# A change to a kernel

A Trainium2 kernel in Tile for eight cores. Each change is traced through the code before it is run; then its result is given, and at the end why.

## The inputs

From the reference program:

~~~python
D_MODEL = 1024
BATCH = 1
SEQ = 512
DEPTH = 1
GRID_W = 64
CTX_LEN = 256
D_INNER = 2 * D_MODEL
HEAD_DIM = 64
N_HEADS = D_INNER // HEAD_DIM
N_GROUPS = 8
HPG = N_HEADS // N_GROUPS
D_STATE = 128
SSM_CONV = 4
SSM_PAD = (2, 1)
CHUNK = 128
D_CONF = D_MODEL
CONF_KERNEL = 31
CONF_PAD = (CONF_KERNEL // 2, CONF_KERNEL // 2)
EPS = 1e-6
GN = N_GROUPS * D_STATE
X_END = D_INNER
B_END = X_END + GN
C_END = B_END + GN
DT_END = C_END + 2 * N_HEADS
Z_END = DT_END + D_INNER
GLU_END = Z_END + 2 * D_CONF
CG_END = GLU_END + D_CONF
IN_COLS = CG_END + 2 * D_MODEL
kernel_name = 'hybrid_ssd_conformer_prefix_block'
_first_inputs = setup_float32
_narrow_inputs = setup_float32
~~~

The reference program's inputs, by name, type and shape, before any split over the cores:

~~~text
x: bfloat16 [1, 512, 1024]
c: bfloat16 [1, 1024]
ctx: bfloat16 [1, 256, 1024]
c_ctx: bfloat16 [1024]
w_mod: bfloat16 [1, 1024, 3072]
b_mod: bfloat16 [1, 3072]
norm_w: bfloat16 [1, 1024]
w_in: bfloat16 [1, 1024, 11328]
ssm_conv_w: bfloat16 [1, 4, 4096]
ssm_conv_b: bfloat16 [1, 4096]
dt_bias: bfloat16 [1, 2, 32]
a_log: bfloat16 [1, 2, 32]
d_skip: bfloat16 [1, 32]
ssm_norm_w: bfloat16 [1, 2048]
w_out_ssm: bfloat16 [1, 2048, 1024]
conf_conv_w: bfloat16 [1, 31, 1024]
conf_conv_b: bfloat16 [1, 1024]
conf_ln_w: bfloat16 [1, 1024]
conf_ln_b: bfloat16 [1, 1024]
w_out_conf: bfloat16 [1, 1024, 1024]
w_out: bfloat16 [1, 1024, 1024]
final_norm_w: bfloat16 [1024]
~~~

## The kernel

This version passes the check below.

~~~python
from contextlib import ExitStack
import concourse.bass as bass
import concourse.tile as tile
from concourse import mybir
BF = mybir.dt.bfloat16
F32 = mybir.dt.float32
AF = mybir.ActivationFunctionType
ALU = mybir.AluOpType
SH = ("core_a", "core_b", "hbm")
GROUPS = [list(range(8))]
EPS = 1e-6
def input_shard_spec():
    return {
        "dt_bias": (None, None, SH),
        "a_log": (None, None, SH),
        "d_skip": (None, SH),
        "ssm_norm_w": (None, SH),
        "conf_conv_w": (None, None, SH),
        "conf_conv_b": (None, SH),
        "conf_ln_w": (None, SH),
        "conf_ln_b": (None, SH),
    }
def kernel(tc, ins, outs):
    nc = tc.nc
    V, S, G, T = nc.vector, nc.scalar, nc.gpsimd, nc.tensor
    out = outs[0]
    NS = mybir.DependencyInfo(mybir.DependencyClass.NoSync, mybir.DependencyReason.DATA)
    SY = mybir.DependencyInfo(mybir.DependencyClass.Sync, mybir.DependencyReason.DATA)
    with ExitStack() as st:
        sb = st.enter_context(tc.sbuf_pool(name="sb", bufs=1))
        wk = st.enter_context(tc.sbuf_pool(name="wk", bufs=2))
        dp = st.enter_context(tc.tile_pool(name="dp", bufs=1, space=bass.MemoryType.DRAM))
        psA = st.enter_context(tc.psum_pool(name="psA", bufs=8))
        st.enter_context(tc.manual_schedule())
        def bank(shape, dt=F32):
            return psA.tile(shape, dt, name="pa", tag="a")
        act_set = S.preload_act_table_set
        act = S.activation
        modall = sb.tile([128, 8, 4], F32, name="modall")
        gr = sb.tile([128, 8, 128], BF, name="gr")
        stall = sb.tile([128, 8, 24], F32, name="stall")
        tgA = [sb.tile([128, 8, 64], BF, name=f"tgA{b}") for b in range(2)]
        uA = sb.tile([128, 8, 64], BF, name="uA")
        ynA = [sb.tile([128, 8, 64], BF, name=f"ynA{h}") for h in range(2)]
        fall = [sb.tile([128, 8, 256], BF, name=f"fall{h}") for h in range(2)]
        shared = [modall, gr, stall, *tgA, uA, *ynA, *fall]
        cc = st.enter_context(tc.collective(replica_groups=GROUPS, shared_outs=[t[:] for t in shared], sems=len(shared)))
        sems = list(cc.sems)
        ALL = dict(repeat="R p f -> S p R f")
        SCAT = dict(rearrange="R p S f -> S p R f")
        def send(dst, src, mode):
            sem = sems.pop(0)
            cc.remote_dma_broadcast_einops(dst[:], src, remote_sem=sem, **mode)
            cc.wait_inc(sem, 16, acquire=[dst[:]])
        PR = sb.tile([16, 128], BF, name="PR")
        PR2 = sb.tile([32, 128], BF, name="PR2")
        S.dma_start(out=PR[0:8, :], in_=ins["c"][0].rearrange("(k p) -> k p", p=128))
        S.dma_start(out=PR[8:16, :], in_=ins["c_ctx"][:].rearrange("(k p) -> k p", p=128))
        xb = sb.tile([128, 6, 1024], BF, name="xb", tag="tX")
        xt, ct = xb[:, 0:4, :], xb[:, 4:6, :]
        def xload(t, eng=nc.sync):
            eng.dma_start(out=xt[:, t, :], in_=ins["x"][0][t * 128:(t + 1) * 128, :])
        xload(0)
        xload(1, S)
        act_set("natural_log_exp_and_others")
        psync = nc.sync.partition_id()
        wmv = ins["w_mod"][0].rearrange("(k p) c -> p k c", p=128)
        wmod = sb.tile([128, 8, 256], BF, name="wmod", tag="tM")
        wmg = sb.tile([128, 8, 128], BF, name="wmg")
        nc.sync.dma_start(out=wmod[:], in_=wmv[:, :, bass.ds(psync * 256, 256)])
        xload(2)
        xload(3)
        wv = ins["w_in"][0].rearrange("(k p) c -> p k c", p=128)
        wx = sb.tile([128, 8, 256], BF, name="wx", tag="tWX")
        wxv = wv[:, :, bass.ds(psync * 256, 256)]
        nc.sync.dma_start(out=wx[:, 0:4], in_=wxv[:, 0:4])
        ident = sb.tile([128, 128], BF, name="ident")
        G.memset(ident[:], 0.0)
        G.affine_select(out=ident[:], in_=ident[:], compare_op=ALU.not_equal, fill=1.0, base=0,
                        pattern=[[-1, 128]], channel_multiplier=1)
        G.dma_start(out=PR2[0:8, :], in_=ins["norm_w"][0].rearrange("(k p) -> k p", p=128))
        G.dma_start(out=PR2[8:32, :], in_=ins["b_mod"][0].rearrange("(k p) -> k p", p=128))
        ppool = nc.gpsimd.partition_id()
        P2 = sb.tile([64, 128], BF, name="P2")
        G.dma_start(out=P2[0:31, :], in_=ins["conf_conv_w"][0])
        G.dma_start(out=P2[31:32, :], in_=ins["conf_conv_b"][:, :])
        G.dma_start(out=P2[32:33, :], in_=ins["conf_ln_w"][:, :])
        G.dma_start(out=P2[33:34, :], in_=ins["conf_ln_b"][:, :])
        G.dma_start(out=P2[34:36, :], in_=ins["ssm_norm_w"][0].rearrange("(k p) -> k p", p=128))
        CWr = sb.tile([8, 512], BF, name="CWr")
        cw = ins["ssm_conv_w"][0]
        cb = ins["ssm_conv_b"]
        ones = sb.tile([128, 128], BF, name="ones")
        onesf = sb.tile([128, 128], F32, name="onesf")
        eps = sb.tile([128, 1], F32, name="eps")
        V.memset(eps[:], EPS)
        V.memset(ones[:], 1.0)
        V.memset(onesf[:], 1.0)
        inv256 = sb.tile([128, 128], BF, name="inv256")
        V.memset(inv256[:], 1.0 / 256)
        mhalf = sb.tile([128, 8], F32, name="mhalf")
        V.memset(mhalf[:], -0.5)
        RP = sb.tile([128, 2, 4, 776], BF, name="RP", tag="tRP")
        for lo, hi in ((0, 2), (514, 518), (774, 776)):
            V.memset(RP[:, :, :, lo:hi], 0.0)
        pvec = nc.vector.partition_id()
        PC = sb.tile([128, 36], F32, name="PC")
        wcol = sb.tile([128, 4, 8], BF, name="wcol")
        Up = sb.tile([128, 760], BF, name="Up", tag="tUP")
        V.memset(Up[:], 0.0)
        V.memset(wcol[96:128, :, 7:8], 0.0)
        def tri(name, dt, cm, step, op):
            m = sb.tile([128, 128], dt, name=name)
            G.affine_select(out=m[:], in_=(onesf if dt == F32 else ones)[:], compare_op=op, fill=0.0, base=0,
                            pattern=[[step, 128]], channel_multiplier=cm)
            return m
        pr_ps = bank([128, 128], BF)
        T.transpose(pr_ps[:, 0:16], PR[0:16, :], ident[0:16, 0:16])
        md_ps = bank([128, 2, 2])
        mod1 = sb.tile([128, 2, 2], F32, name="mod1")
        ms = sb.tile([128, 12], F32, name="ms")
        rstd = sb.tile([128, 6], F32, name="rstd")
        xn = sb.tile([128, 6, 1024], BF, name="xn", tag="tN")
        hT = sb.tile([128, 8, 768], BF, name="hT", tag="tH")
        def sumsq(eng, src, dst):
            n = src.shape[-1]
            jk = wk.tile([128, 1024], BF, name="jk")
            if eng == 0:
                act(jk[:, 0:n], src, AF.Square, scale=1.0 / 32, accum_out=dst)
            else:
                V.scalar_tensor_tensor(out=jk[:, 0:n], in0=src, scalar=1.0 / 1024, in1=src, op0=ALU.mult, op1=ALU.mult,
                                       accum_out=dst)
        def rms_sum(i, src, eng):
            if eng == 2:
                sumsq(0, src[:, 0:512], ms[:, i:i + 1])
                sumsq(1, src[:, 512:1024], ms[:, 6 + i:7 + i])
                V.tensor_tensor(out=ms[:, i:i + 1], in0=ms[:, i:i + 1], in1=ms[:, 6 + i:7 + i], op=ALU.add)
            else:
                sumsq(eng, src, ms[:, i:i + 1])
        def rms_halves(i):
            sumsq(0, xt[:, i, 0:512], ms[:, i:i + 1])
            sumsq(1, xt[:, i, 512:1024], ms[:, 6 + i:7 + i])
        def rms_add(i):
            V.tensor_tensor(out=ms[:, i:i + 1], in0=ms[:, i:i + 1], in1=ms[:, 6 + i:7 + i], op=ALU.add)
        def rms_rstd(i):
            act(rstd[:, i:i + 1], ms[:, i:i + 1], AF.Ln, bias=eps[:])
            act(rstd[:, i:i + 1], rstd[:, i:i + 1], AF.Exp, scale=-0.5)
        def rms_apply(i, src):
            V.tensor_scalar(out=xn[:, i, :], in0=src, scalar1=rstd[:, i:i + 1], scalar2=None, op0=ALU.mult)
        Ax = sb.tile([128, 2, 8], F32, name="Ax")
        Sx = sb.tile([128, 2, 8], F32, name="Sx")
        def modulate(dst, src, j, k, eng):
            if eng == 0:
                act(dst, src, AF.Identity, bias=Sx[:, j, k:k + 1], scale=Ax[:, j, k:k + 1])
            else:
                V.tensor_scalar(out=dst, in0=src, scalar1=Ax[:, j, k:k + 1], scalar2=Sx[:, j, k:k + 1],
                                op0=ALU.mult, op1=ALU.add)
        xps = [[bank([128, 4, 256], BF) for _ in range(2)] for _ in range(2)]
        def xtrans(i):
            for k in range(8):
                T.transpose(xps[i // 2][k // 4][:, k % 4, 128 * (i % 2):128 * (i % 2) + 128], xn[:, i, 128 * k:128 * k + 128], ident[:])
        PRT = sb.tile([128, 32], F32, name="PRT")
        rms_sum(0, xt[:, 0, :], 2)
        cT = sb.tile([128, 16], F32, name="cT")
        ce = sb.tile([128, 16], F32, name="ce")
        act(ce[:], pr_ps[:, 0:16], AF.Exp, scale=-1.0)
        V.tensor_copy(cT[:], pr_ps[:, 0:16])
        V.tensor_scalar(out=ce[:], in0=ce[:], scalar1=1.0, scalar2=None, op0=ALU.add)
        V.reciprocal(ce[:], ce[:])
        sc = sb.tile([128, 2, 8], BF, name="sc")
        V.tensor_tensor(out=sc[:].rearrange("p a b -> p (a b)"), in0=ce[:], in1=cT[:], op=ALU.mult)
        rms_sum(1, xt[:, 1, :], 2)
        rms_rstd(0)
        T.transpose(pr_ps[:, 16:48], PR2[:], ident[0:32, 0:32])
        for b in range(2):
            for k in range(8):
                T.matmul(md_ps[:, b, :], lhsT=wmod[:, k, 128 * b:128 * b + 128], rhs=sc[:, :, k], start=(k == 0), stop=(k == 7))
        rms_apply(0, xt[:, 0, :])
        V.tensor_copy(PRT[:], pr_ps[:, 16:48])
        V.tensor_scalar(out=PRT[:, 16:24], in0=PRT[:, 16:24], scalar1=1.0, scalar2=None, op0=ALU.add)
        i_mod1 = V.tensor_copy(mod1[:], md_ps[:])
        send(modall, mod1[:].rearrange("p a b -> p (a b)"), ALL)
        G.dma_start(out=CWr[0:4, 0:256], in_=cw[:, bass.ds(ppool * 256, 256)])
        G.dma_start(out=CWr[4:5, 0:256], in_=cb[:, bass.ds(ppool * 256, 256)])
        for j in range(2):
            G.dma_start(out=CWr[0:4, 256 + 128 * j:384 + 128 * j], in_=cw[:, bass.ds(ppool * 128 + 2048 + 1024 * j, 128)])
            G.dma_start(out=CWr[4:5, 256 + 128 * j:384 + 128 * j], in_=cb[:, bass.ds(ppool * 128 + 2048 + 1024 * j, 128)])
        xtrans(0)
        mview = modall[:].rearrange("p r (b t) -> p t r b", t=2)
        def mod_coef(j):
            V.tensor_tensor(out=Ax[:, j, :], in0=mview[:, j, 4:8], in1=PRT[:, 16:24], op=ALU.add)
            V.tensor_tensor(out=Sx[:, j, :], in0=mview[:, j, 0:4], in1=PRT[:, 8:16], op=ALU.add)
            V.tensor_tensor(out=Ax[:, j, :], in0=Ax[:, j, :], in1=PRT[:, 0:8], op=ALU.mult)
        rms_rstd(1)
        rms_apply(1, xt[:, 1, :])
        xtrans(1)
        rms_halves(2)
        rms_halves(3)
        rms_add(2)
        rms_rstd(2)
        rms_add(3)
        rms_rstd(3)
        rms_apply(2, xt[:, 2, :])
        xtrans(2)
        def mod_half(h, k, eng):
            modulate(hT[:, k, 256 * h:256 * h + 256], xps[h][k // 4][:, k % 4, :], 0, k, eng)
        mod_coef(0)
        KS = (0, 4, 1, 5, 2, 6, 3, 7)
        for k in range(4):
            mod_half(0, k, 1)
            mod_half(0, 4 + k, 0)
            if k == 1:
                rms_apply(3, xt[:, 3, :])
                xtrans(3)
        for k in range(4):
            mod_half(1, k, 1)
            mod_half(1, 4 + k, 0)
        def wload(name, base, mul, n):
            w = sb.tile([128, 8, n], BF, name=name, tag="t" + name.upper())
            src = wv[:, :, bass.ds(psync * mul + base, n)] if mul else wv[:, :, base:base + n]
            return w, nc.sync.dma_start(out=w[:], in_=src)
        gated = [nc.sync.dma_start(out=wx[:, 4:8], in_=wxv[:, 4:8])]
        wq = [sb.tile([128, 2, 8, 128], BF, name=f"wq{i}", tag=f"tQ{i}") for i in range(2)]
        wgb, wga, wB, wC = (wq[i][:, j] for i in range(2) for j in range(2))
        def qload(w, base):
            gated.append(nc.sync.dma_start(out=w, in_=wv[:, :, bass.ds(psync * 128 + base, 128)]))
        wdt, g = wload("wdt", 4096, 0, 64)
        gated.append(g)
        qload(wgb, 7232)
        for t in range(2):
            gated.append(nc.sync.dma_start(out=ct[:, t, :], in_=ins["ctx"][0][t * 128:(t + 1) * 128, :]))
        small = sb.tile([128, 20], BF, name="small")
        gated.append(nc.sync.dma_start(out=small[:, 0:8], in_=ins["dt_bias"][0].rearrange("a b -> (a b)").partition_broadcast(128)))
        gated.append(nc.sync.dma_start(out=small[:, 8:16], in_=ins["a_log"][0].rearrange("a b -> (a b)").partition_broadcast(128)))
        qload(wga, 6208)
        qload(wB, 2048)
        qload(wC, 3072)
        wcg, g = wload("wcg", 8256, 128, 128)
        gated.append(g)
        for g in gated:
            tc.add_manual_dep(g.ins, i_mod1.ins.name, SY, reason="weights behind the modulation exchange")
        nc.sync.dma_start(out=wmg[:], in_=wmv[:, :, bass.ds(psync * 128 + 2048, 128)])
        wz, _ = wload("wz", 4160, 256, 256)
        wgt, _ = wload("wgt", 9280, 256, 256)
        Qf = tri("Qf", BF, -1, 1, ALU.is_ge)
        Qb = tri("Qb", BF, 1, -1, ALU.is_ge)
        Pf = tri("Pf", BF, 1, -1, ALU.is_gt)
        Pb = tri("Pb", BF, -1, 1, ALU.is_gt)
        Qff = tri("Qff", F32, -1, 1, ALU.is_ge)
        Qbf = tri("Qbf", F32, 1, -1, ALU.is_ge)
        G.dma_start(out=small[:, 16:20], in_=ins["d_skip"][0].partition_broadcast(128))
        bmr = sb.tile([128, 128], BF, name="bmr")
        G.dma_start(out=bmr[:], in_=ins["b_mod"][0][bass.ds(ppool * 128 + 2048, 128)].partition_broadcast(128))
        def own(ap):
            return ap.rearrange("p (s h t) -> p h s t", h=2, t=32)
        def toks(p):
            return p[:].rearrange("p (h s t) -> p h s t", h=2, t=32)
        def dt_mm(c):
            for k in range(8):
                T.matmul(dt_ps[:, c, :], lhsT=hT[:, k, 128 * c:128 * c + 128], rhs=wdt[:, k, :], start=(k == 0), stop=(k == 7))
        def pack(b0, b1, lo, hi):
            for u in range(2):
                p0, q0 = 64 * u, 64 - 64 * u
                nc.sync.dma_start(out=RP[q0:q0 + 64, u, b0:b1, lo:hi - 1], in_=RP[p0:p0 + 64, u, b0:b1, lo + 1:hi])
        def fill(b, lo, p):
            n = p.shape[-1]
            S.copy(RP[0:64, 0, b, lo:lo + n], p[0:64, :])
            V.tensor_copy(RP[64:128, 1, b, lo:lo + n], p[64:128, :])
        def proj(w, col, tok0, n):
            p = bank([128, n])
            for k in range(8):
                T.matmul(p[:], lhsT=w[:, k, col:col + 128], rhs=hT[:, k, tok0:tok0 + n], start=(k == 0), stop=(k == 7))
            return p
        dts = sb.tile([128, 6, 8], F32, name="dts")
        da = sb.tile([128, 6, 8], F32, name="da")
        dtr = sb.tile([128, 6, 8], F32, name="dtr")
        sp = sb.tile([128, 6, 8], F32, name="sp")
        aneg = sb.tile([128, 8], F32, name="aneg")
        def dt_chain(lo, n):
            r = dtr[:, lo:lo + n, :]
            s_ = sp[:, lo:lo + n, :]
            V.tensor_tensor(out=r.rearrange("p c (d r) -> p c d r", d=2),
                            in0=dt_ps[:, lo:lo + n, :].rearrange("p c (d h) -> p c d h", d=2)[:, :, :, bass.ds(pvec * 4, 4)],
                            in1=small[:, 0:8].rearrange("p (d r) -> p d r", d=2).unsqueeze(1).broadcast_to([128, n, 2, 4]), op=ALU.add)
            act(s_, r, AF.Abs)
            act(s_, s_, AF.Exp, scale=-1.0)
            act(s_, s_, AF.Ln, bias=1.0)
        def dt_finish(lo, n):
            r = dtr[:, lo:lo + n, :]
            s_ = sp[:, lo:lo + n, :]
            V.scalar_tensor_tensor(out=dts[:, lo:lo + n, :], in0=r, scalar=0.0, in1=s_, op0=ALU.max, op1=ALU.add)
            V.scalar_tensor_tensor(out=da[:, lo:lo + n, :], in0=dts[:, lo:lo + n, :], scalar=-1.0,
                                   in1=aneg[:].unsqueeze(1).broadcast_to([128, n, 8]), op0=ALU.mult, op1=ALU.mult)
        blocks = ((wx, 0), (wx, 128), (wB, 0), (wC, 0))
        dgc = sb.tile([128, 2, 4, 2, 64], BF, name="dgc", tag="tDG")
        QD = sb.tile([128, 4, 2, 4, 128], BF, name="QD", tag="tGm")
        def qd(c, d):
            for r in range(4):
                if d == 0:
                    V.tensor_scalar(out=QD[:, c, 0, r, :], in0=Qf[:], scalar1=da[:, c, r:r + 1], scalar2=None, op0=ALU.mult)
                else:
                    G.tensor_scalar(out=QD[:, c, 1, r, :], in0=Qb[:], scalar1=da[:, c, 4 + r:5 + r], scalar2=1.0, op0=ALU.mult, op1=ALU.mult)
        px = [bank([128, 512]) for _ in range(2)]
        for h in range(2):
            for i, k in enumerate(KS):
                for b in range(2):
                    T.matmul(px[b][:, 256 * h:256 * h + 256], lhsT=wx[:, k, 128 * b:128 * b + 128], rhs=hT[:, k, 256 * h:256 * h + 256],
                             start=(i == 0), stop=(i == 7))
        dt_ps = bank([128, 6, 64])
        for c in range(4):
            dt_mm(c)
        mod_coef(1)
        rms_sum(4, ct[:, 0, :], 0)
        rms_sum(5, ct[:, 1, :], 1)
        act(aneg[:], small[:, 8:16], AF.Exp)
        rms_rstd(4)
        rms_rstd(5)
        for i in range(4, 6):
            rms_apply(i, ct[:, i - 4, :])
        for b in range(2):
            fill(b, 2, px[b])
        pack(0, 2, 0, 516)
        dt_chain(0, 4)
        dt_finish(0, 4)
        for c in range(4):
            qd(c, 1)
        p2_ps = bank([128, 64], BF)
        T.transpose(p2_ps[:, 0:36], P2[0:36, :], ident[0:36, 0:36])
        V.tensor_copy(PC[:], p2_ps[:, 0:36])
        qd(0, 0)
        cps = [bank([128, 4, 256], BF) for _ in range(2)]
        for i in range(2):
            for k in range(8):
                T.transpose(cps[k // 4][:, k % 4, 128 * i:128 * i + 128], xn[:, 4 + i, 128 * k:128 * k + 128], ident[:])
        for k in range(8):
            modulate(hT[:, k, 512:768], cps[k // 4][:, k % 4, :], 1, k, k // 4)
        qd(1, 0)
        pb = proj(wgb, 0, 0, 512)
        sg_ = sb.tile([128, 512], F32, name="sg_", tag="tSG")
        act(sg_[:], pb[:], AF.Abs)
        act(sg_[:], sg_[:], AF.Exp, scale=-1.0)
        act(sg_[:], sg_[:], AF.Ln, bias=1.0)
        V.scalar_tensor_tensor(out=sg_[:], in0=pb[:], scalar=0.0, in1=sg_[:], op0=ALU.min, op1=ALU.subtract)
        act(sg_[:], sg_[:], AF.Exp)
        qd(2, 0)
        pa = proj(wga, 0, 0, 512)
        V.tensor_tensor(out=Up[:, 0:752].rearrange("p (a b) -> p a b", b=94)[:, :, 15:79], in0=pa[:].rearrange("p (a b) -> p a b", b=64),
                        in1=sg_[:].rearrange("p (a b) -> p a b", b=64), op=ALU.mult)
        qd(3, 0)
        R = sb.tile([128, 4, 752], BF, name="R", tag="tR")
        Ud = dp.tile([128, 760], BF, name="Ud")
        nc.sync.dma_start(out=Ud[:], in_=Up[:])
        woc = sb.tile([128, 8, 1024], BF, name="woc")
        wocv = ins["w_out_conf"][0].rearrange("(k p) c -> p k c", p=128)
        nc.sync.dma_start(out=woc[:, 0:2], in_=wocv[:, 0:2])
        for q in range(4):
            nc.sync.dma_start(out=R[32 * q:32 * q + 32], in_=Ud[:, q:q + 752].rearrange("(j c) x -> c j x", j=4))
        CWT = sb.tile([128, 4, 5], F32, name="CWT")
        cw_ps = bank([128, 4, 16], BF)
        for b in range(4):
            T.transpose(cw_ps[:, b, 0:5], CWr[0:5, 128 * b:128 * b + 128], ident[0:5, 0:5])
        S.copy(CWT[:], cw_ps[:, :, 0:5])
        p = proj(wB, 0, 0, 512)
        fill(2, 2, p)
        for c in range(4, 6):
            dt_mm(c)
        dt_chain(4, 2)
        p = proj(wC, 0, 0, 512)
        dt_finish(4, 2)
        fill(3, 2, p)
        pack(2, 4, 0, 516)
        for k in (2, 4):
            nc.sync.dma_start(out=woc[:, k:k + 2], in_=wocv[:, k:k + 2])
        I4 = sb.tile([128, 32], BF, name="I4")
        G.tensor_tensor(out=I4[:], in0=ident[:, 0:32], in1=ident[:, 32:64], op=ALU.add)
        for q in range(2, 4):
            G.tensor_tensor(out=I4[:], in0=I4[:], in1=ident[:, 32 * q:32 * q + 32], op=ALU.add)
        for q in range(4):
            n = 8 if q < 3 else 7
            for j in range(4):
                G.tensor_copy(wcol[32 * q:32 * q + 32, j, 0:n], PC[32 * j:32 * j + 32, q:31:4])
        WD = sb.tile([128, 32, 32], BF, name="WD")
        G.tensor_tensor(out=WD[:], in0=wcol[:].rearrange("p j m -> p (j m)").unsqueeze(2).broadcast_to([128, 32, 32]),
                        in1=I4[:].unsqueeze(1).broadcast_to([128, 32, 32]), op=ALU.mult)
        I2 = sb.tile([128, 64], BF, name="I2")
        G.tensor_tensor(out=I2[:], in0=ident[:, 0:64], in1=ident[:, 64:128], op=ALU.add)
        CWP = sb.tile([128, 2, 4, 2], F32, name="CWP")
        G.tensor_copy(CWP[0:64, 0], CWT[0:64, :, 0:4:2])
        G.tensor_copy(CWP[64:128, 0], CWT[0:64, :, 1:4:2])
        G.tensor_copy(CWP[0:64, 1], CWT[64:128, :, 1:4:2])
        G.tensor_copy(CWP[64:128, 1], CWT[64:128, :, 0:4:2])
        for b in (2, 3, 0, 1):
            for u in range(2):
                for j in range(2):
                    G.tensor_scalar(out=dgc[:, u, b, j, :], in0=I2[:], scalar1=CWP[:, u, b, j:j + 1], scalar2=1.0, op0=ALU.mult, op1=ALU.mult)
        scb = sb.tile([128, 8, 128], BF, name="scb")
        G.tensor_copy(scb[:], sc[:, 0, :].unsqueeze(2).broadcast_to([128, 8, 128]))
        G.tensor_scalar(out=bmr[:], in0=bmr[:], scalar1=0.5, scalar2=1.0, op0=ALU.mult, op1=ALU.mult)
        dskc = sb.tile([128, 2], F32, name="dskc")
        for h in range(2):
            G.tensor_copy(dskc[64 * h:64 * h + 64, :], small[64 * h:64 * h + 64, 16 + h:20:2])
        dgs = sb.tile([128, 2, 128], BF, name="dgs")
        for b in range(2):
            G.tensor_scalar(out=dgs[:, b, :], in0=ident[:], scalar1=dskc[:, b:b + 1], scalar2=1.0, op0=ALU.mult, op1=ALU.mult)
        M4 = sb.tile([128, 128], F32, name="M4")
        G.tensor_copy(M4[:].rearrange("p (a b) -> p a b", b=32), I4[:].unsqueeze(1).broadcast_to([128, 4, 32]))
        E = sb.tile([128, 4, 512], BF, name="E", tag="tM")
        def seg(c):
            sg = bank([128, 512])
            T.matmul(sg[:], lhsT=Pf[:], rhs=QD[:, c, 0].rearrange("p r l -> p (r l)"), start=True, stop=False)
            T.matmul(sg[:], lhsT=Pb[:], rhs=QD[:, c, 1].rearrange("p r l -> p (r l)"), start=False, stop=True)
            act(E[:, c, :], sg[:], AF.Exp)
        seg(0)
        seg(1)
        for b, (w, col) in enumerate(blocks[:3]):
            p = proj(w, col, 512, 256)
            fill(b, 518, p)
            if b == 0:
                seg(2)
        pack(0, 3, 516, 776)
        wo = sb.tile([128, 8, 1024], BF, name="wo", tag="tX")
        wov = ins["w_out"][0].rearrange("(k p) c -> p k c", p=128)
        wosv = ins["w_out_ssm"][0].rearrange("(k p) c -> p k c", p=128)
        nc.sync.dma_start(out=woc[:, 6:8], in_=wocv[:, 6:8])
        cs = bank([128, 2, 6, 8])
        T.matmul(cs[:, 0], lhsT=onesf[:], rhs=da[:], start=True, stop=True)
        T.matmul(cs[:, 1, :, 0:4], lhsT=Qff[:], rhs=da[:, :, 0:4], start=True, stop=True)
        T.matmul(cs[:, 1, :, 4:8], lhsT=Qbf[:], rhs=da[:, :, 4:8], start=True, stop=True)
        dec = sb.tile([128, 2, 6, 8], F32, name="dec")
        act(dec[:].rearrange("p x a b -> p (x a b)"), cs[:].rearrange("p x a b -> p (x a b)"), AF.Exp)
        csb = sb.tile([128, 2, 6, 8], F32, name="csb")
        V.tensor_copy(csb[:], cs[:])
        we = sb.tile([128, 6, 8], F32, name="we")
        V.tensor_tensor(out=we[:], in0=csb[:, 0], in1=csb[:, 1], op=ALU.subtract)
        V.tensor_tensor(out=we[:, 4, 0:4], in0=we[:, 4, 0:4], in1=csb[:, 0, 5, 0:4], op=ALU.add)
        V.tensor_tensor(out=we[:, 5, 4:8], in0=we[:, 5, 4:8], in1=csb[:, 0, 4, 4:8], op=ALU.add)
        seg(3)
        act(we[:].rearrange("p a b -> p (a b)"), we[:].rearrange("p a b -> p (a b)"), AF.Exp)
        V.tensor_tensor(out=we[:], in0=we[:], in1=dts[:], op=ALU.mult)
        cf = bank([128, 8, 64])
        for m in range(8):
            for j in range(4):
                T.matmul(cf[32 * j:32 * j + 32], lhsT=WD[:, 8 * j + m, :],
                         rhs=R[:, j, :].rearrange("p (a b) -> p a b", b=94)[:, :, 4 * m:4 * m + 64],
                         start=(m == 0), stop=(m == 7), skip_group_check=True)
        uc = sb.tile([128, 512], BF, name="uc")
        act(uc[:], cf[:].rearrange("p a b -> p (a b)"), AF.Identity, bias=PC[:, 31:32])
        gp = bank([128, 128])
        for k in range(8):
            T.matmul(gp[:], lhsT=scb[:, k, :], rhs=wmg[:, k, :], start=(k == 0), stop=(k == 7))
        grow = sb.tile([128, 128], BF, name="grow")
        V.scalar_tensor_tensor(out=grow[:], in0=gp[:], scalar=0.5, in1=bmr[:], op0=ALU.mult, op1=ALU.add)
        send(gr, grow[:], ALL)
        act_set("silu_and_others")
        xsT = sb.tile([128, 4, 768], BF, name="xsT")
        def conv(b, col, tok0, n):
            cv = bank([128, n])
            for j in range(2):
                for u, r_ in enumerate((RP[:, 0], RP[:, 1])):
                    T.matmul(cv[64 * u:64 * u + 64, :], lhsT=dgc[:, u, b, j, :], rhs=r_[:, b, col + 2 * j:col + 2 * j + n],
                             start=(j == 0), stop=(j == 1), skip_group_check=True)
            return act(xsT[:, b, tok0:tok0 + n], cv[:], AF.Silu, bias=CWT[:, b, 4:5])
        conv(2, 0, 0, 512)
        ut = bank([128, 4, 128], BF)
        st6 = sb.tile([128, 4, 6], F32, name="st6")
        for i in range(4):
            T.transpose(ut[:, i, :], uc[:, 128 * i:128 * i + 128], ident[:])
        for i in range(4):
            i_st6 = V.bn_stats(st6[:, i, :], ut[:, i, :])
        send(stall, st6[:].rearrange("p a b -> p (a b)"), ALL)
        i_gate = conv(2, 516, 512, 256)
        flight = [i_gate] * 4
        def paced(g):
            tc.add_manual_dep(g.ins, flight.pop(0).ins.name, SY, reason="paced load")
            flight.append(g)
        for k in range(8):
            paced(nc.sync.dma_start(out=wo[:, k], in_=wov[:, k]))
        xo = sb.tile([32, 2, 1024], BF, name="xo")
        fnw = sb.tile([128, 256], BF, name="fnw")
        for h in range(2):
            nc.sync.dma_start(out=xo[:, h, :], in_=ins["x"][0][bass.ds(psync * 32 + 256 * h, 32), :])
        for q in range(4):
            nc.sync.dma_start(out=fnw[32 * q:32 * q + 32, :], in_=ins["final_norm_w"][256 * q:256 * q + 256].partition_broadcast(32))
        wos = []
        for name, n in (("tN", 6), ("tR", 3), ("tQ0", 1), ("tRP", 6)):
            t = sb.tile([128, n, 1024], BF, name="wos" + name, tag=name)
            wos += [t[:, i] for i in range(n)]
        conv(3, 0, 0, 512)
        for b in range(2):
            conv(b, 516, 512, 256)
        for b in range(2):
            conv(b, 0, 0, 512)
        for k in range(16):
            paced(nc.sync.dma_start(out=wos[k], in_=wosv[:, k]))
        xtk = sb.tile([128, 6, 256], BF, name="xtk")
        Btk = sb.tile([128, 6, 128], BF, name="Btk")
        SM = sb.tile([128, 2, 4, 128], BF, name="SM")
        sz = sb.tile([128, 2, 512], BF, name="sz")
        xw = sb.tile([128, 2, 6, 256], BF, name="xw")
        xd = sb.tile([128, 2, 4, 256], BF, name="xd", tag="tWX")
        hst = sb.tile([128, 2, 4, 256], BF, name="hst")
        Gm = sb.tile([128, 2, 4, 512], BF, name="Gm", tag="tGm")
        def mk_xw(d, c, n=1):
            V.tensor_tensor(out=xw[:, d, c:c + n].rearrange("p c (r q) -> p c r q", q=64),
                            in0=xtk[:, c:c + n].rearrange("p c (r q) -> p c r q", q=64),
                            in1=we[:, c:c + n, 4 * d:4 * d + 4].unsqueeze(3).broadcast_to([128, n, 4, 64]), op=ALU.mult)
        un = sb.tile([128, 4, 128], BF, name="un")
        ub = bank([128, 4, 128], BF)
        bt_ps = bank([128, 6, 128], BF)
        for c in range(6):
            T.transpose(bt_ps[:, c, :], xsT[:, 2, 128 * c:128 * c + 128], ident[:])
        S.copy(Btk[:], bt_ps[:])
        tpc = bank([128, 2, 256], BF)
        for c in range(2):
            for b in range(2):
                T.transpose(tpc[:, c, 128 * b:128 * b + 128], xsT[:, b, 512 + 128 * c:640 + 128 * c], ident[:])
        V.tensor_copy(xtk[:, 4:6, :], tpc[:])
        sT = bank([128, 4, 128])
        for c in range(4):
            T.matmul(sT[:, c, :], lhsT=xsT[:, 2, 128 * c:128 * c + 128], rhs=xsT[:, 3, 128 * c:128 * c + 128], start=True, stop=True)
        for d in range(2):
            mk_xw(d, 4, 2)
        sTc = sb.tile([128, 4, 128], BF, name="sTc")
        S.copy(sTc[:], sT[:])
        tpx = bank([128, 4, 256], BF)
        for c in range(4):
            for b in range(2):
                T.transpose(tpx[:, c, 128 * b:128 * b + 128], xsT[:, b, 128 * c:128 * c + 128], ident[:])
        S.copy(xtk[:, 0:4, :], tpx[:])
        for d in range(2):
            mk_xw(d, (0, 3)[d])
        for d in range(2):
            mk_xw(d, 1, 2)
        def mk_xd(d):
            G.tensor_tensor(out=xd[:, d].rearrange("p c (r q) -> p c r q", q=64),
                            in0=xtk[:, 0:4].rearrange("p c (r q) -> p c r q", q=64),
                            in1=dts[:, 0:4, 4 * d:4 * d + 4].unsqueeze(3).broadcast_to([128, 4, 4, 64]), op=ALU.mult)
        mk_xd(0)
        mvr = sb.tile([128, 4, 2], F32, name="mvr")
        st2 = sb.tile([128, 4, 48], F32, name="st2")
        V.tensor_copy(st2[:].rearrange("p i (r s) -> p i r s", s=6), stall[:].rearrange("p r (i s) -> p i r s", s=6))
        for i in range(4):
            V.bn_aggr(mvr[:, i, :], st2[:, i, :])
        lr = sb.tile([128, 4], F32, name="lr")
        V.tensor_scalar(out=lr[:], in0=mvr[:, :, 1], scalar1=EPS, scalar2=None, op0=ALU.add)
        G.tensor_tensor(out=lr[:], in0=lr[:], in1=mhalf[:, 0:4], op=ALU.pow)
        mk_xd(1)
        p = proj(wz, 0, 0, 512)
        act(sz[:, 0, :], p[:], AF.Silu)
        for d in range(2):
            hp = bank([128, 256])
            T.matmul(hp[:], lhsT=Btk[:, 4, :], rhs=xw[:, d, 4, :], start=True, stop=False)
            T.matmul(hp[:], lhsT=Btk[:, 5, :], rhs=xw[:, d, 5, :], start=False, stop=True)
            S.copy(hst[:, d, (0, 3)[d], :], hp[:])
        def step_mm(n):
            kps = bank([128, 2, 256])
            for d in range(2):
                c = (n, 3 - n)[d]
                T.matmul(kps[:, d, :], lhsT=Btk[:, c, :], rhs=xw[:, d, c, :], start=True, stop=True)
            return kps
        def step_dve(n, kps):
            hm = wk.tile([128, 2, 256], F32, name="hm")
            for d in range(2):
                c = (n, 3 - n)[d]
                V.tensor_tensor(out=hm[:, d].rearrange("p (r q) -> p r q", q=64), in0=hst[:, d, c].rearrange("p (r q) -> p r q", q=64),
                                in1=dec[:, 0, c, 4 * d:4 * d + 4].unsqueeze(2).broadcast_to([128, 4, 64]), op=ALU.mult)
            for d in range(2):
                c = (n, 3 - n)[d]
                nx = (c + 1, c - 1)[d]
                V.tensor_tensor(out=hst[:, d, nx, :], in0=hm[:, d], in1=kps[:, d, :], op=ALU.add)
        nb = sb.tile([128, 4], F32, name="nb")
        V.scalar_tensor_tensor(out=nb[:], in0=mvr[:, :, 0], scalar=-1.0, in1=lr[:], op0=ALU.mult, op1=ALU.mult)
        k0 = step_mm(0)
        p = proj(wz, 128, 0, 512)
        act(sz[:, 1, :], p[:], AF.Silu)
        k1 = step_mm(1)
        k2 = step_mm(2)
        scg = sb.tile([128, 512], BF, name="scg")
        p = proj(wcg, 0, 0, 512)
        act(scg[:], p[:], AF.Silu)
        for i in range(4):
            act(un[:, i, :], ut[:, i, :], AF.Identity, bias=nb[:, i:i + 1], scale=lr[:, i:i + 1])
        for d in range(2):
            V.tensor_tensor(out=SM[:, d], in0=sTc[:], in1=(Qf, Qb)[d][:].unsqueeze(1).broadcast_to([128, 4, 128]), op=ALU.mult)
        step_dve(0, k0)
        step_dve(1, k1)
        step_dve(2, k2)
        def mk_G(c):
            for d in range(2):
                (G if c == 3 else V).tensor_tensor(out=Gm[:, d, c].rearrange("p (r l) -> p r l", r=4), in0=E[:, c].rearrange("p (r l) -> p r l", r=4),
                                in1=SM[:, d, c, :].unsqueeze(1).broadcast_to([128, 4, 128]), op=ALU.mult)
        def scale_wo(eng, k):
            eng.tensor_tensor(out=wo[:, k, :], in0=wo[:, k, :], in1=gr[:].rearrange("p a b -> p (a b)"), op=ALU.mult)
        yo = sb.tile([128, 4, 512], BF, name="yo")
        def yoff(c):
            p = bank([128, 512])
            for d in range(2):
                T.matmul(p[:, 256 * d:256 * d + 256], lhsT=xsT[:, 3, 128 * c:128 * c + 128], rhs=hst[:, d, c, :], start=True, stop=True)
            V.tensor_tensor(out=yo[:, c].rearrange("p (a q) -> p a q", q=64), in0=p[:].rearrange("p (a q) -> p a q", q=64),
                            in1=dec[:, 1, c, :].unsqueeze(2).broadcast_to([128, 8, 64]), op=ALU.mult)
        mk_G(3)
        scale_wo(G, 4)
        for c in range(3):
            mk_G(c)
        tg = sb.tile([128, 2, 512], BF, name="tg")
        def gate(b):
            p = proj(wgt, 128 * b, 0, 512)
            act(own(tg[:, b, :]), toks(p), AF.Tanh, scale=0.5)
            send(tgA[b], tg[:, b, :].rearrange("p (s f) -> p s f", s=8), SCAT)
        gate(0)
        scale_wo(G, 5)
        for i in range(4):
            T.transpose(ub[:, i, :], un[:, i, :], ident[:])
        us = sb.tile([128, 512], BF, name="us")
        act(us[:], ub[:].rearrange("p a b -> p (a b)"), AF.Silu, bias=PC[:, 33:34], scale=PC[:, 32:33])
        uf = sb.tile([128, 512], BF, name="uf")
        V.tensor_tensor(out=own(uf[:]), in0=toks(us), in1=toks(scg), op=ALU.mult)
        send(uA, uf[:].rearrange("p (s f) -> p s f", s=8), SCAT)
        for c in range(4):
            yoff(c)
        gate(1)
        for k in (6, 7):
            scale_wo(G, k)
        act_set("natural_log_exp_and_others")
        def ydiag(y, b):
            for c in range(4):
                for d in range(2):
                    for rr in range(2):
                        r = 2 * b + rr
                        T.matmul(y[64 * rr:64 * rr + 64, 128 * c:128 * c + 128], lhsT=xd[:, d, c, 64 * r:64 * r + 64],
                                 rhs=Gm[:, d, c, 128 * r:128 * r + 128], start=(c == 0 and d == 0), stop=False, skip_group_check=True)
        ys = [bank([128, 512]) for _ in range(2)]
        for b in range(2):
            ydiag(ys[b], b)
        yg = sb.tile([128, 2, 512], BF, name="yg")
        sq = sb.tile([128, 2, 512], BF, name="sq", tag="tSG")
        gl = sb.tile([128, 512], F32, name="gl")
        grs = sb.tile([128, 512], BF, name="grs")
        ygw = sb.tile([128, 2, 512], BF, name="ygw", tag="tWCG")
        ynS = [sb.tile([128, 8, 2, 32], BF, name=f"ynS{h}") for h in range(2)]
        HS = [slice(0, 256), slice(256, 512)]
        def yend(h):
            for b in range(2):
                for c in (2 * h, 2 * h + 1):
                    for d in range(2):
                        T.matmul(ys[b][:, 128 * c:128 * c + 128], lhsT=yo[:, c, 256 * d + 128 * b:256 * d + 128 * b + 128],
                                 rhs=ident[:], start=False, stop=False, skip_group_check=True)
                T.matmul(ys[b][:, HS[h]], lhsT=dgs[:, b, :], rhs=xsT[:, b, HS[h]], start=False, stop=True, skip_group_check=True)
                V.tensor_tensor(out=yg[:, b, HS[h]], in0=ys[b][:, HS[h]], in1=sz[:, b, HS[h]], op=ALU.mult)
                if b == 1:
                    V.tensor_tensor(out=sq[:, b, HS[h]], in0=yg[:, b, HS[h]], in1=yg[:, b, HS[h]], op=ALU.mult)
                else:
                    act(sq[:, b, HS[h]], yg[:, b, HS[h]], AF.Square)
            for b in range(2):
                V.tensor_scalar(out=ygw[:, b, HS[h]], in0=yg[:, b, HS[h]], scalar1=PC[:, 34 + b:35 + b], scalar2=None, op0=ALU.mult)
        def gnorm(h):
            gm = bank([128, 256])
            for b in range(2):
                T.matmul(gm[:], lhsT=inv256[:], rhs=sq[:, b, HS[h]], start=(b == 0), stop=(b == 1))
            act(gl[:, HS[h]], gm[:], AF.Ln, bias=eps[:])
            act(grs[:, HS[h]], gl[:, HS[h]], AF.Exp, scale=-0.5)
            V.tensor_tensor(out=ynS[h][:].rearrange("p s b t -> p b s t"), in0=ygw[:, :, HS[h]].rearrange("p b (s t) -> p b s t", t=32),
                            in1=grs[:, HS[h]].rearrange("p (s t) -> p s t", t=32).unsqueeze(1).broadcast_to([128, 2, 8, 32]), op=ALU.mult)
            send(ynA[h], ynS[h][:].rearrange("p s b t -> p s (b t)"), SCAT)
        def own_mm(p, lhs, rhs, first, last):
            for q in range(4):
                T.matmul(p[32 * q:32 * q + 32, :], lhsT=lhs, rhs=rhs[:, 256 * q:256 * q + 256],
                         start=first, stop=last, skip_group_check=True)
        br = sb.tile([128, 2, 2, 256], BF, name="br", tag="tUP")
        def conf_out(h):
            p = bank([128, 256])
            for r in range(8):
                own_mm(p, uA[:, r, 32 * h:32 * h + 32], woc[:, r, :], r == 0, r == 7)
            S.copy(br[:, 0, h], p[:])
        def ssm_out(h):
            p = bank([128, 256])
            for r in range(8):
                if h and r == 2:
                    final(0)
                for b in range(2):
                    own_mm(p, ynA[h][:, r, 32 * b:32 * b + 32], wos[2 * r + b], r == 0 and b == 0, r == 7 and b == 1)
            S.copy(br[:, 1, h], p[:])
        m2 = sb.tile([128, 2, 2, 4, 32], BF, name="m2")
        mg = sb.tile([128, 2, 2, 4, 32], BF, name="mg")
        def back(a, h):
            t = [bank([128, 4, 32], BF) for _ in range(2)]
            if a and h:
                wout(1, m2, (0,))
            for j in range(2):
                T.transpose(t[j][:].rearrange("p a b -> p (a b)"), br[:, a, h, 128 * j:128 * j + 128], ident[:])
            if a and h:
                wout(1, m2, (1,))
            for j in range(2):
                dst = (m2, mg)[a][:, h, j]
                g = tgA[j][:, 4 * (1 - a):4 * (1 - a) + 4, 32 * h:32 * h + 32]
                V.scalar_tensor_tensor(out=dst, in0=g, scalar=1.0, in1=t[j][:], op0=ALU.add, op1=ALU.mult)
                if a and h == 0:
                    V.tensor_tensor(out=dst, in0=dst, in1=m2[:, h, j], op=ALU.add)
        ops = [bank([128, 256]) for _ in range(2)]
        def wout_pre(h):
            for q in range(4):
                T.matmul(ops[h][32 * q:32 * q + 32, :], lhsT=ident[0:32, 0:32], rhs=xo[:, h, 256 * q:256 * q + 256],
                         start=True, stop=False, skip_group_check=True)
        def wout(h, src=mg, js=(0, 1)):
            for j in js:
                for q in range(4):
                    own_mm(ops[h], src[:, h, j, q, :], wo[:, 2 * q + j, :], False, src is mg and j == 1 and q == 3)
        fo = sb.tile([128, 2, 256], BF, name="fo")
        fs = sb.tile([128, 2], F32, name="fs")
        fr = sb.tile([128, 2], F32, name="fr")
        def final_sum(h):
            jj = wk.tile([128, 256], BF, name="jj")
            act(jj[:], ops[h][:], AF.Square, scale=1.0 / 32, accum_out=fs[:, h:h + 1])
        def final(h):
            ft = bank([128, 1])
            T.matmul(ft[:], lhsT=M4[:], rhs=fs[:, h:h + 1], start=True, stop=True)
            act(fr[:, h:h + 1], ft[:], AF.Ln, bias=eps[:])
            act(fr[:, h:h + 1], fr[:, h:h + 1], AF.Exp, scale=-0.5)
            V.scalar_tensor_tensor(out=fo[:, h], in0=ops[h][:], scalar=fr[:, h:h + 1], in1=fnw[:], op0=ALU.mult, op1=ALU.mult)
            send(fall[h], fo[:, h], ALL)
        def store(h):
            dst = out[0].rearrange("(h r t) c -> h t r c", h=2, t=32)[h]
            for q in range(4):
                (nc.sync, nc.scalar)[q % 2].dma_start(out=dst[:, :, 256 * q:256 * q + 256], in_=fall[h][32 * q:32 * q + 32, :, :])
        yend(0)
        yend(1)
        gnorm(0)
        conf_out(0)
        gnorm(1)
        wout_pre(0)
        wout_pre(1)
        back(0, 0)
        for k in range(4):
            scale_wo(V, k)
        conf_out(1)
        ssm_out(0)
        back(0, 1)
        back(1, 0)
        wout(0)
        final_sum(0)
        ssm_out(1)
        back(1, 1)
        wout(1)
        final_sum(1)
        final(1)
        store(0)
        store(1)
~~~

## The check

Each version is built for the chip and then run in the instruction-level simulator with its race detector on. The run must end, and the outputs must be finite and agree with the reference within bounds. A version can fail by a data race, a semaphore race, a deadlock, NaN or inf, wrong values, a read of memory that it has not written, or a refusal by the build. The simulator fills memory that was never written with NaN and refuses most reads of bytes that still belong to an earlier tile. Tile gives a tile its slot at its first write; tiles of one tag take their slots in the order in which the code first writes them, while other ready work may be reordered; a deadlock over slots is found when the kernel is built. The race detector takes semaphore waits and drains, with what follows from them, as order. Queue order serves between TensorE's matmuls and transposes, except in the row-tile case below; on another engine it does not order a compute instruction's write after an earlier compute instruction's read, whatever the distance. It also counts as data races, when nothing orders them, two engines on one PSUM bank and 32-partition quadrant, reads included; two matmuls from different row tiles of one tiling mode into one bank and quadrant; and two Pool instructions in which different Q7 cores both read or both write the same 16 partitions, the cores being counted from each operand's start partition. A wait on an engine's compute instruction covers its earlier compute instructions. Most reads of SBUF or PSUM bytes last written under another tensor's name are refused, padding included.

## Change 1, to the kernel above

~~~diff
--- before.py
+++ after.py
@@ -114,8 +114,14 @@
             G.affine_select(out=m[:], in_=(onesf if dt == F32 else ones)[:], compare_op=op, fill=0.0, base=0,
                             pattern=[[step, 128]], channel_multiplier=cm)
             return m
+        wu = bank([128, 128])
+        def warm(n):
+            for _ in range(n):
+                T.matmul(wu[:], lhsT=ones[:], rhs=ones[:], start=True, stop=True)
+        warm(20)
         pr_ps = bank([128, 128], BF)
         T.transpose(pr_ps[:, 0:16], PR[0:16, :], ident[0:16, 0:16])
+        warm(24)
         md_ps = bank([128, 2, 2])
         mod1 = sb.tile([128, 2, 2], F32, name="mod1")
         ms = sb.tile([128, 12], F32, name="ms")
@@ -140,11 +146,9 @@
         def rms_halves(i):
             sumsq(0, xt[:, i, 0:512], ms[:, i:i + 1])
             sumsq(1, xt[:, i, 512:1024], ms[:, 6 + i:7 + i])
-        def rms_add(i):
-            V.tensor_tensor(out=ms[:, i:i + 1], in0=ms[:, i:i + 1], in1=ms[:, 6 + i:7 + i], op=ALU.add)
-        def rms_rstd(i):
-            act(rstd[:, i:i + 1], ms[:, i:i + 1], AF.Ln, bias=eps[:])
-            act(rstd[:, i:i + 1], rstd[:, i:i + 1], AF.Exp, scale=-0.5)
+        def rms_rstd(i, n=1):
+            act(rstd[:, i:i + n], ms[:, i:i + n], AF.Ln, bias=eps[:])
+            act(rstd[:, i:i + n], rstd[:, i:i + n], AF.Exp, scale=-0.5)
         def rms_apply(i, src):
             V.tensor_scalar(out=xn[:, i, :], in0=src, scalar1=rstd[:, i:i + 1], scalar2=None, op0=ALU.mult)
         Ax = sb.tile([128, 2, 8], F32, name="Ax")
@@ -171,13 +175,10 @@
         V.tensor_tensor(out=sc[:].rearrange("p a b -> p (a b)"), in0=ce[:], in1=cT[:], op=ALU.mult)
         rms_sum(1, xt[:, 1, :], 2)
         rms_rstd(0)
-        T.transpose(pr_ps[:, 16:48], PR2[:], ident[0:32, 0:32])
         for b in range(2):
             for k in range(8):
                 T.matmul(md_ps[:, b, :], lhsT=wmod[:, k, 128 * b:128 * b + 128], rhs=sc[:, :, k], start=(k == 0), stop=(k == 7))
         rms_apply(0, xt[:, 0, :])
-        V.tensor_copy(PRT[:], pr_ps[:, 16:48])
-        V.tensor_scalar(out=PRT[:, 16:24], in0=PRT[:, 16:24], scalar1=1.0, scalar2=None, op0=ALU.add)
         i_mod1 = V.tensor_copy(mod1[:], md_ps[:])
         send(modall, mod1[:].rearrange("p a b -> p (a b)"), ALL)
         G.dma_start(out=CWr[0:4, 0:256], in_=cw[:, bass.ds(ppool * 256, 256)])
@@ -194,27 +195,37 @@
         rms_rstd(1)
         rms_apply(1, xt[:, 1, :])
         xtrans(1)
+        warm(6)
+        T.transpose(pr_ps[:, 16:48], PR2[:], ident[0:32, 0:32])
         rms_halves(2)
         rms_halves(3)
-        rms_add(2)
-        rms_rstd(2)
-        rms_add(3)
-        rms_rstd(3)
-        rms_apply(2, xt[:, 2, :])
-        xtrans(2)
+        V.tensor_tensor(out=ms[:, 2:4], in0=ms[:, 2:4], in1=ms[:, 8:10], op=ALU.add)
+        rms_rstd(2, 2)
+        V.tensor_copy(PRT[:], pr_ps[:, 16:48])
+        V.tensor_scalar(out=PRT[:, 16:24], in0=PRT[:, 16:24], scalar1=1.0, scalar2=None, op0=ALU.add)
         def mod_half(h, k, eng):
             modulate(hT[:, k, 256 * h:256 * h + 256], xps[h][k // 4][:, k % 4, :], 0, k, eng)
         mod_coef(0)
-        KS = (0, 4, 1, 5, 2, 6, 3, 7)
+        warm(12)
+        px = [bank([128, 512]) for _ in range(2)]
+        def px_mm(h, k, i):
+            for b in range(2):
+                T.matmul(px[b][:, 256 * h:256 * h + 256], lhsT=wx[:, k, 128 * b:128 * b + 128], rhs=hT[:, k, 256 * h:256 * h + 256],
+                         start=(i == 0), stop=(i == 7))
         for k in range(4):
             mod_half(0, k, 1)
             mod_half(0, 4 + k, 0)
-            if k == 1:
-                rms_apply(3, xt[:, 3, :])
-                xtrans(3)
+            px_mm(0, 4 + k, 2 * k)
+            px_mm(0, k, 2 * k + 1)
+            if k in (0, 2):
+                i = 2 + k // 2
+                rms_apply(i, xt[:, i, :])
+                xtrans(i)
         for k in range(4):
             mod_half(1, k, 1)
             mod_half(1, 4 + k, 0)
+            px_mm(1, 4 + k, 2 * k)
+            px_mm(1, k, 2 * k + 1)
         def wload(name, base, mul, n):
             w = sb.tile([128, 8, n], BF, name=name, tag="t" + name.upper())
             src = wv[:, :, bass.ds(psync * mul + base, n)] if mul else wv[:, :, base:base + n]
@@ -300,12 +311,6 @@
                     V.tensor_scalar(out=QD[:, c, 0, r, :], in0=Qf[:], scalar1=da[:, c, r:r + 1], scalar2=None, op0=ALU.mult)
                 else:
                     G.tensor_scalar(out=QD[:, c, 1, r, :], in0=Qb[:], scalar1=da[:, c, 4 + r:5 + r], scalar2=1.0, op0=ALU.mult, op1=ALU.mult)
-        px = [bank([128, 512]) for _ in range(2)]
-        for h in range(2):
-            for i, k in enumerate(KS):
-                for b in range(2):
-                    T.matmul(px[b][:, 256 * h:256 * h + 256], lhsT=wx[:, k, 128 * b:128 * b + 128], rhs=hT[:, k, 256 * h:256 * h + 256],
-                             start=(i == 0), stop=(i == 7))
         dt_ps = bank([128, 6, 64])
         for c in range(4):
             dt_mm(c)
@@ -313,8 +318,7 @@
         rms_sum(4, ct[:, 0, :], 0)
         rms_sum(5, ct[:, 1, :], 1)
         act(aneg[:], small[:, 8:16], AF.Exp)
-        rms_rstd(4)
-        rms_rstd(5)
+        rms_rstd(4, 2)
         for i in range(4, 6):
             rms_apply(i, ct[:, i - 4, :])
         for b in range(2):
~~~

### Trace

**Step 1: the hunks in order.**
- Hunk 1 adds `wu`, a new tile in tag "a" of `psA`, plus `warm(n)`, and calls `warm(20)` and `warm(24)` around the first transpose into `pr_ps`.
- Hunk 2 drops `rms_add` and gives `rms_rstd` a width `n`. It touches `ms` and `rstd`.
- Hunk 3 removes the transpose of `PR2` into `pr_ps[:, 16:48]` and the two `PRT` lines from their early place.
- Hunk 4 puts them back later, merges the `ms[:, 2:4]` addition, adds `warm(6)` and `warm(12)`, and drops `KS`. It moves `px` and its matmuls into the two `mod_half` loops, and moves `rms_apply`/`xtrans` for tiles 2 and 3 into the first loop.
- Hunk 5 removes the old `px` block.
- Hunk 6 replaces `rms_rstd(4)` and `rms_rstd(5)` by `rms_rstd(4, 2)`.

**Step 2: are the operands of `warm` legal and written?** The line is `T.matmul(wu[:], lhsT=ones[:], rhs=ones[:], start=True, stop=True)`. `ones` is [128,128] bf16 in SBUF, filled by `V.memset(ones[:], 1.0)` above it. The output is 128 fp32 columns, 512 bytes, within one bank. Each matmul starts fresh and nothing reads `wu`, so the accumulation state in that bank affects no other value while `wu` holds it.

**Step 3: does the ninth PSUM tile block?** First writes in tag "a", in code order, are: `wu` 1, `pr_ps` 2, `md_ps` 3, `xps[0][0]` 4, `xps[0][1]` 5. In the first loop at k=0, `px_mm(0, 4, 0)` writes `px[0]` 6 and `px[1]` 7. Then `xtrans(2)` writes `xps[1][0]` 8 and `xps[1][1]` 9. The ninth needs a released slot. The last access of `wu` is `warm(12)`, written before the loop. `md_ps` was last read by `i_mod1`, and `pr_ps` by the `PRT` copy, both earlier too. Number 9 can therefore take a slot.

Continuing in turn: `dt_ps` 10, `p2_ps` 11, `cps` 12 and 13, `pb` 14, `pa` 15, `cw_ps` 16, the `wB` product 17, the `wC` product 18. If slots rotate, 18 falls on the slot of `dt_ps`, whose last reader is in `dt_chain(4, 2)`, written before `proj(wC, 0, 0, 512)`. `pb` falls on `px[0]`, whose last readers are in `fill(0, 2, px[0])`, also before it. No cycle over slots appears.

**Step 4: the moved transpose into `pr_ps`.** Columns 0:16 are read by `act(ce[:], pr_ps[:, 0:16], ...)` and `V.tensor_copy(cT[:], ...)` before the second transpose writes 16:48. The two accesses share a bank, but Tile's same-bank dependencies order TensorE behind those readers. The columns are disjoint, and 16 and 32 are even bf16 counts, so the paired-slot writes of a 2-byte transpose stay inside 16:48. `PR2` is filled by two `G.dma_start` lines well above.

**Step 5: is `PRT` ready for its reader?** Apart from the in-place `+1.0` line, the only readers are in `mod_coef`. The copy and the `+1.0` on 16:24 now stand directly before `mod_coef(0)`, so every read in `mod_coef` follows both writes.

**Step 6: the widened statistics.** `rms_halves(2)` writes `ms` columns 2 and 8, and `rms_halves(3)` writes 3 and 9. The merged line adds 8:10 onto 2:4, which pairs 2 with 8 and 3 with 9. `rms_rstd(2, 2)` then fills `rstd[:, 2:4]`. Later, `rms_sum(4, ..., 0)` and `rms_sum(5, ..., 1)` fill columns 4 and 5 in full, and `rms_rstd(4, 2)` covers both. No call to `rms_add` and no use of `KS` remains.

**Step 7: the accumulation order in `px`.** For h=0: k=0 gives `px_mm(0, 4, 0)` and `px_mm(0, 0, 1)`; k=1 gives slices 5 and 1 with i=2, 3; k=3 gives slices 7 and 3 with i=6, 7. `start` is true once and `stop` once for each b, and all eight slices occur. The h=1 group starts on columns 256:512 of the same bank. The PSUM page of the Trainium skill says a first matmul clears the written-bits of the whole 2 KiB bank but not the data. The h=0 sums have had their last addition by then, so they survive. The transposes in between go to the banks of `xps[1]`.

**Step 8: are `hT` and `xps` ready inside the loops?** `px_mm(0, 4 + k, ...)` follows `mod_half(0, 4 + k, 0)`, and `px_mm(0, k, ...)` follows `mod_half(0, k, 1)`. `mod_half(0, ...)` reads `xps[0]`, filled by `xtrans(0)` and `xtrans(1)`. `xtrans(2)` comes at k=0 and `xtrans(3)` at k=2, both before the second loop reads `xps[1]`. The moving operand is sound.

**Step 9: who writes the stationary operand `wx` before these reads?** The first load is `nc.sync.dma_start(out=wx[:, 0:4], in_=wxv[:, 0:4])`, near the top, covering slices 0 to 3. The other half is `gated = [nc.sync.dma_start(out=wx[:, 4:8], in_=wxv[:, 4:8])]`. That line stands after both `mod_half` loops, below `def wload`, and no hunk moves it. The old `px` block came after it; the new one comes before it.

First trip, k=0: `px_mm(0, 4 + k, 2 * k)` is `px_mm(0, 4, 0)`, with `lhsT=wx[:, 4, 0:128]`. At that point in the code nothing has written `wx[:, 4]`. Middle trip, k=1: `wx[:, 5]`, the same. Last trip of the second loop: `px_mm(1, 7, 6)` reads `wx[:, 7]`, still before the load.

**Step 10: could the load arrive in time anyway?** Tile derives dependencies from code order. The matmuls come first, so the load of `wx[:, 4:8]` becomes a write after their reads and must wait for them. Its manual dependency on `i_mod1` only adds another wait. No semaphore makes a matmul wait for the load, so on every schedule slices 4 to 7 are read as never-written SBUF. `wx` is the first tenant of tag "tWX", since `xd` comes much later, so the bytes are not shown to hold an earlier tile's data; they are the simulator's NaN fill.

**Step 11: where the values would go.** The i=0 matmul with NaN weights fills both halves of `px`. `fill(b, 2, px[b])` would carry that into `RP` and on to the convolutions. The NaN is thus the consequence, and the read of unwritten bytes is the cause met first.

**Step 12: weighing.** The slots, `PRT`, the statistics and the accumulation flags hold up. The certain fault is the read of `wx[:, 4:8]` ahead of the only line that writes it, met at the first `px_mm` call. The forecast is failure by a read of never-written memory; the same fault reported through its NaN product would be the second-ranked description.

Verdict before the run: it reads memory that it has not written, or goes out of bounds (chance of passing: 3 in 100).

### Result

The version read memory that it had not written, or went out of bounds.

~~~text
concourse.bass_interp.WorkerFailure: Worker process crashed during simulation: 1 (exit code 1), 2 (exit code 1), 3 (exit code 1), 4 (exit code 1), 5 (exit code 1), 6 (exit code 1), 7 (exit code 1), 8 (exit code 1)
Worker 1 raised RuntimeError: Attempt to read data for sbuf tensor wx_135 (id: 21) accessed memory that's uninitialized
(The other workers' errors are in this exception's `raised`, and on stderr.)
~~~

## Trying a fix

Step 9 found this fault: all eight workers failed, and worker 1's message names `wx_135` (id 21), the tile `wx`, whose slices 4 to 7 the moved `px_mm` calls read before their load. The load must precede the first loop and keep its dependency on `i_mod1`.

~~~diff
--- before.py
+++ after.py
@@ -208,4 +208,5 @@
         mod_coef(0)
         warm(12)
+        gated = [nc.sync.dma_start(out=wx[:, 4:8], in_=wxv[:, 4:8])]
         px = [bank([128, 512]) for _ in range(2)]
         def px_mm(h, k, i):
@@ -231,5 +232,4 @@
             src = wv[:, :, bass.ds(psync * mul + base, n)] if mul else wv[:, :, base:base + n]
             return w, nc.sync.dma_start(out=w[:], in_=src)
-        gated = [nc.sync.dma_start(out=wx[:, 4:8], in_=wxv[:, 4:8])]
         wq = [sb.tile([128, 2, 8, 128], BF, name=f"wq{i}", tag=f"tQ{i}") for i in range(2)]
         wgb, wga, wB, wC = (wq[i][:, j] for i in range(2) for j in range(2))
~~~

With the load written first, every matmul on `wx[:, 4:8]` waits for it. No other sync DMA lies between the two places, so that queue keeps its order, and `i_mod1` already exists, so the later manual dependency closes no cycle. The ninth PSUM tile still needs the slot of `wu`, `md_ps` or `pr_ps`, all last used earlier. A fault hidden in the interleaved transposes and accumulations is the remaining, small risk. Chance of passing: 91 in 100.

The patched version passed the check.

The run confirms the cure: with the load of `wx[:, 4:8]` written before the first `px_mm`, the matmuls wait for it and the check passes; the patched version was not run on a chip. The interleaved `px_mm` calls, `warm` and the widened statistics all stay, and the load keeps its dependency on `i_mod1`. The patch gives up no part of the change. No hunk was tested alone.

## Why change 1 failed

Tile takes dependencies from code order. A load written below the matmuls that read its bytes therefore waits for them, rather than the reverse. In the passing kernel both `wx` loads stood above the `px` block, and that order protected the matmuls. That slice 4 was the one refused is likely, since the message gives no index.

A chip would be harmed too: by the code's own order the matmuls would multiply whatever SBUF held in slices 4 to 7 (not run).

The trace in hindsight. The forecast was right. Step 9 decided it, by setting the two `wx` loads against the first `px_mm`; step 10 showed that the late load could not come first. The pass of the patched version, which moves only that load, bears both out.

Step 1 is wrong in one detail: only tile 2's `rms_apply` and `xtrans` move into the first loop; tile 3's stood there already, under `if k == 1:`, and move to k=2. This does not touch the cause. Step 3's count holds: `wu` to `px[1]` are seven first writes, `xps[1][0]` is the eighth and `xps[1][1]` the ninth, with `bufs=8`. Its rotation of slots remains an assumption, but both versions reached the simulator, and a deadlock over slots is found when the kernel is built.

To carry over. When an instruction is moved earlier in a Tile kernel, check each slice that it reads, a matmul's weights included, for a write, by a load or by an engine, that stands above the new place in code order.
